# Hybrid attention block with adaptive modulation and a product-key expert layer

A Trainium2 kernel in Tile, and a series of changes to it. Each change is traced through the code, then its result is given.

The kernel normalises 256 tokens of width 2048, scales and shifts them by columns of `modc`, projects them in four groups `kg` of 512 input rows, runs two kinds of attention heads, adds the gated result to the residual and then applies a top-16 product-key expert layer. The modulation columns of group 0 come from `first_ada`: TensorE accumulates shift and scale products on single partitions of the PSUM bank `ada_ps`, ScalarE copies them to `rows`, and small matmuls with `strips` turn them into columns that VectorE adds to the bias in `cols`. Most large products split fp32 operands into `hi` and `lo` parts and add three matmuls in PSUM; some pieces run directly in fp32. Weights stream in by DMA through tagged tiles with a fixed number of slots. Semaphores are generated from each tile's reads and writes, and a slot passes on when every access to its holder is done.

## The inputs

The reference program's inputs, by name, type and shape:

~~~text
x: float32 [1, 256, 2048]
c: float32 [1, 2048]
w_ada: float32 [1, 2048, 12288]
b_ada: float32 [1, 12288]
w_in: float32 [1, 2048, 4160]
g_q_lat: float32 [1, 512]
g_kv_lat: float32 [1, 512]
w_uq: float32 [1, 512, 1536]
w_uk: float32 [1, 512, 1024]
w_uv: float32 [1, 512, 1024]
g_out_a: float32 [1, 1024]
g_out_b: float32 [1, 1024]
w_o: float32 [1, 2048, 2048]
ln1_g: float32 [1, 2048]
ln1_b: float32 [1, 2048]
w_pq: float32 [1, 2048, 2048]
sub_key_1: float32 [1, 128, 128]
sub_key_2: float32 [1, 128, 128]
u_table: float32 [1, 16384, 2048]
v_table: float32 [1, 16384, 2048]
ln2_g: float32 [1, 2048]
ln2_b: float32 [1, 2048]
~~~

## The kernel

This version passes the check below. Parts that the changes do not touch are left out, as marked.

~~~python
import itertools
from contextlib import ExitStack
import numpy as np
import concourse.bass as bass
import concourse.tile as tile
from concourse import mybir
from concourse._compat import with_exitstack
F32 = mybir.dt.float32
F32R = mybir.dt.float32r
BF16 = mybir.dt.bfloat16
U32 = mybir.dt.uint32
AF = mybir.ActivationFunctionType
ALU = mybir.AluOpType
AX = mybir.AxisListType
PSUM = bass.MemoryType.PSUM
DRAM = bass.MemoryType.DRAM
P = 128
T = 256
D = 2048
KC = D // P
NKEY = 128
HEADS = 8
TOPK = 16
ALPHA = 2.0 ** 0.25
NEG = -1.0e30
LOWEST = -3.4e38
C_IDENT, C_IOTA = 0, 128
C_COSA, C_SINA, C_COSB, C_SINB = 256, 288, 320, 384
C_NEGA, C_CNT, C_NEGB = 448, 832, 1216
C_END = 1600
V_BADA, V_GQ, V_GKV, V_GOUT = 0, 96, 100, 104
V_C = 120
V_END = 136
F32_PIECES = (3, 2, 2, 2)
PULLS = (2, 1, 1, 3, 0, 1, 1, 1, 3, 1, 0, 1)
PULL_WO = (2, 3, 0, 1, 1, 1, 1, 1, 0, 0, 1, 2)
WO_ORDER = ((0, 2), (0, 3), (1, 2), (1, 3), (1, 1), (0, 0), (1, 0), (0, 1), (2, 0), (2, 1), (2, 2), (2, 3))
IN_ORDER = (
# ... lines 39 to 43 left out
LT_SLOT = (8, 4)
RAW_RING = (0, 1, 2)
PULL_PQ = (4, 4, 0, 0, 2, 0, 0, 5, 6, 0, 2, 0)
Q_FIRST = 2
EARLY = 10.4
LATE = 6
PULL_U = (2.32, 2.23, 1.88, 1.67, 1.83, 2.15, 2.15, 2.41, 2.57, 2.53, 2.28, 2.75, 2.72, 3.19, 2.79, 3.42)
SH1, SC1, G1, SH2, SC2, G2 = 0, 16, 32, 48, 64, 80
@with_exitstack
def tile_hybrid_peer_block(ctx: ExitStack, tc: tile.TileContext, a, out):
    nc = tc.nc
    base = ctx.enter_context(tc.tile_pool(name="base", bufs=1))
    stream = ctx.enter_context(tc.tile_pool(name="stream", bufs=2))
    dram = ctx.enter_context(tc.tile_pool(name="dram", bufs=1, space=DRAM))
    psum = ctx.enter_context(tc.tile_pool(name="psum", bufs=2, space=PSUM))
    def bank(tag, name):
        return psum.tile([P, 512], F32, tag=tag, name=name, bufs=4 if tag == "mm" else 2)
    def banks8(name):
        return [bank(("mm", "mm", "mm", "mm", "tr", "tr", "sm", "sm")[i], f"{name}{i}") for i in range(8)]
    def bcast_row(dst, src_row):
        n = dst.shape[-1]
        nc.sync.dma_start(dst, bass.AP(tensor=src_row.tensor, offset=src_row.offset, ap=[[0, P], [1, n]]))
    def load_piece(src, name, pool=None):
        raw = (pool or stream).tile([P, 4, 512], F32, tag="raw", name=f"raw_{name}", bufs=1 if pool else 3)
        nc.sync.dma_start(raw, src)
        return raw
    ready = {}
    def prepare(src, name):
        ready[name] = piece(src, name)
    def piece(src, name, pool=None):
        if name in ready:
            return ready.pop(name)
        raw = load_piece(src, name, pool)
        parts = []
        for j in range(2):
            hi = stream.tile([P, 2, 512], F32R, tag="hi", name=f"hi_{name}_{j}", bufs=4)
            nc.scalar.copy(hi, raw[:, 2 * j:2 * j + 2, :])
            lo = stream.tile([P, 2, 512], F32R, tag="lo", name=f"lo_{name}_{j}", bufs=4)
            nc.vector.tensor_sub(lo, raw[:, 2 * j:2 * j + 2, :], hi.bitcast(F32))
            parts.append((hi, lo))
        return parts
    def natural_mm(pss, src, k0, name, first, last):
        for j, (hi, lo) in enumerate(piece(src, name)):
            for th in range(2):
                ts = slice(th * P, (th + 1) * P)
                for i in range(2):
                    k = k0 + 2 * j + i
                    mm3(pss[th], act_hi[:, k, ts], act_lo[:, k, ts], hi[:, i, :], lo[:, i, :],
                        start=first and j == 0 and i == 0, stop=last and j == 1 and i == 1)
    def transposed_mm(pss, src, k0, name, first, last):
        for j, (hi, lo) in enumerate(piece(src, name)):
            for e in range(4):
                es = slice(e * P, (e + 1) * P)
                for i in range(2):
                    k = k0 + 2 * j + i
                    mm3(pss[e], hi[:, i, es], lo[:, i, es], act_hi[:, k, :], act_lo[:, k, :],
                        start=first and j == 0 and i == 0, stop=last[e] and j == 1 and i == 1)
    def stacked_mm(pss, src, k0, name, first, last):
        for j, (hi, lo) in enumerate(piece(src, name)):
            hi, lo = (w.rearrange("p a (b n) -> p (a b) n", n=2 * P) for w in (hi, lo))
            for e in range(2):
                es = slice(e * P, (e + 1) * P)
                for i in range(4):
                    k = k0 + 4 * j + i
                    nc.tensor.matmul(pss[e], hi[:, i, es], act[:, k], start=first and j == 0 and i == 0, stop=False)
                    nc.tensor.matmul(pss[e][:, 1], lo[:, i, es], act_hi[:, k, :], start=False,
                                     stop=last and j == 1 and i == 3)
    def mm3(o, sh, sl, mh, ml, start, stop):
        nc.tensor.matmul(o, sh, mh, start=start, stop=False)
        nc.tensor.matmul(o, sh, ml, start=False, stop=False)
        nc.tensor.matmul(o, sl, mh, start=False, stop=stop)
    def natural_f32(pss, src, act, name):
        raw = stream.tile([P, 4, 512], F32, tag="raw", name=f"raw_{name}", bufs=3)
        nc.sync.dma_start(raw, src)
        for th in range(2):
            for i in range(4):
                nc.tensor.matmul(pss[th], act[:, i, th * P:(th + 1) * P], raw[:, i, :], start=i == 0, stop=i == 3)
    def transposed_f32(pss, src, act, name):
        raw = stream.tile([P, 4, 512], F32, tag="raw", name=f"raw_{name}", bufs=3)
        nc.sync.dma_start(raw, src)
        for e in range(4):
            for i in range(4):
                nc.tensor.matmul(pss[e][:, :T], raw[:, i, e * P:(e + 1) * P], act[:, i, :], start=i == 0, stop=i == 3)
    def split(hi, lo, src):
        nc.scalar.copy(hi, src)
        nc.vector.tensor_sub(lo, src, hi.bitcast(F32))
    uid = [0]
    last_rstd = [None]
    def rstd_of(pool, var, n, eps):
        uid[0] += 1
        ve = pool.tile([P, n], F32, tag=f"rs_ve{n}", name=f"rs_ve{uid[0]}", bufs=1)
        nc.vector.tensor_scalar(ve, var, eps, None, op0=ALU.add)
        r = pool.tile([P, n], F32, tag=f"rs_r{n}", name=f"rs_r{uid[0]}", bufs=4)
        nc.scalar.activation(r, ve, AF.Sqrt)
        nc.vector.reciprocal(r, r)
        t = pool.tile([P, n], F32, tag=f"rs_t{n}", name=f"rs_t{uid[0]}", bufs=1)
# ... lines 140 to 142 left out
        last_rstd[0] = nc.vector.tensor_mul(r, r, t)
        return r
    def ln_stats(pool, src, eps=1e-5):
        uid[0] += 1
        st = pool.tile([P, 4, 6], F32, tag="ln_st", name=f"ln_st{uid[0]}", bufs=2)
        for i in range(4):
            nc.vector.bn_stats(st[:, i, :], src[:, i * 512:(i + 1) * 512])
        mv = pool.tile([P, 2], F32, tag="ln_mv", name=f"ln_mv{uid[0]}", bufs=2)
        nc.vector.bn_aggr(mv, st)
        return mv, rstd_of(pool, mv[:, 1:2], 1, eps)
    def normalise(dst, src, mv, r):
        nc.vector.tensor_scalar(dst, src, mv[:, 0:1], r, op0=ALU.subtract, op1=ALU.mult)
    ident = base.tile([P, P], F32, name="ident")
    cols = base.tile([P, V_END], F32, name="cols")
    cb = base.tile([P, D], F32, name="cb")
    ones = base.tile([P, P], F32, tag="iota", name="ones")
    nc.vector.memset(ones, 1.0)
    modc = base.tile([P, 96], F32, name="modc")
    modh = base.tile([P, 96], F32, name="modh")
    act = base.tile([P, KC, 2, T], F32R, tag="act", name="act")
    act_hi, act_lo = act[:, :, 0, :], act[:, :, 1, :]
    x1_d = dram.tile([2, P, D], F32, name="x1_d")
    g_d = dram.tile([16, P, NKEY, 16], F32, name="g_d")
    row_d = dram.tile([D], F32, name="row_d")
    def ada(pool, tag, bufs, j):
        w = pool.tile([P, D], F32, tag=tag, name=f"ada{j}", bufs=bufs).rearrange("p (z n) -> p z n", z=2)
        nc.sync.dma_start(w, a["w_ada"][j].rearrange("p (z n) -> p z n", z=2))
        for z in range(2):
            nc.vector.scalar_tensor_tensor(w[:, z, :], w[:, z, :], 1.0, cb[:, z * 1024:(z + 1) * 1024], op0=ALU.mult,
                                           op1=ALU.mult, accum_out=(modc, modh)[z][:, j:j + 1])
    def ada_bias(j0, n):
        one = 1.0 if (SC1 <= j0 < G1 or SC2 <= j0 < G2) else 0.0
        m = modc[:, j0:j0 + n]
        nc.vector.tensor_add(m, m, modh[:, j0:j0 + n])
        nc.vector.scalar_tensor_tensor(m, m, one, cols[:, j0:j0 + n], op0=ALU.add, op1=ALU.add)
    def spread_row(pool, col0, dst):
        ps = bank("sm", "spread")
        nc.tensor.transpose(ps[:16, :P], modc[:, col0:col0 + 16], ident)
        rowt = pool.tile([16, P], F32, name="rowt")
        nc.scalar.copy(rowt, ps[:16, :P])
        nc.sync.dma_start(row_d.rearrange("(c p) -> c p", p=P), rowt)
        bcast_row(dst, row_d)
    def spread_cols(dst, src, name):
        for g in range(4):
            ps = bank("tr", f"{name}_ps{g}")
            for i in range(4):
                dg = stream.tile([P, 2, 512], F32, tag="lo", name=f"{name}_dg{g}_{i}", bufs=4)[:, 0, :P]
                nc.vector.tensor_scalar(dg, ident, src[:, 4 * g + i:4 * g + i + 1], None, op0=ALU.mult)
                nc.tensor.matmul(ps[:, i * P:(i + 1) * P], ones, dg, start=True, stop=True)
            nc.scalar.copy(dst[:, g * 512:(g + 1) * 512], ps)
    def scale_rows(dst, src, r):
        nc.scalar.activation(dst, src, AF.Identity, scale=r)
    with tc.tile_pool(name="front", bufs=1) as front:
        def ada_rest():
            for j in range(G1, SH2):
                ada(front, "ada", 2, j)
                yield
            ada_bias(G1, 16)
            for kg in range(4):
                for i in range(4):
                    for j0 in (SH2, SC2):
                        ada(front, "ada", 2, j0 + 4 * kg + i)
                        yield
                for j0 in (SH2, SC2):
                    ada_bias(j0 + 4 * kg, 4)
        rest = ada_rest()
        def ada_pull(n):
            for _ in range(n):
                next(rest, None)
        pss = {}
        def w_o_piece(step):
            n, kg = WO_ORDER[step]
            order = [k for m, k in WO_ORDER if m == n]
            if kg == order[0]:
                pss[n] = [bank("mm", f"wo_ps{n}_{th}") for th in range(2)]
            natural_mm(pss[n], a["w_o"][n, kg], 4 * kg, f"wo{n}_{kg}", kg == order[0], kg == order[3])
            if 4 <= step < 11:
                n, kg = WO_ORDER[step + 1]
                prepare(a["w_o"][n, kg], f"wo{n}_{kg}")
        with tc.tile_pool(name="mix", bufs=1) as mix, ExitStack() as attn_pool:
            proj = mix.tile([P, 2, 4096], F32, name="proj")
            xnT = mix.tile([P, KC, T], F32, tag="b16", name="xnT")
            xn = []
            nc.sync.dma_start(cols, a["cols"])
            nc.sync.dma_start(ident, a["consts"][:, C_IDENT:C_IDENT + P])
            for th in range(2):
                xt = mix.tile([P, D], F32, tag=f"xt{th}", name=f"xn{th}")
                nc.sync.dma_start(xt, a["x"][th])
                xn.append(xt)
            nc.scalar.activation(cols[:, V_C:V_C + KC], cols[:, V_C:V_C + KC], AF.Silu)
            ada_ps = bank("sm", "ada_ps")
            nc.vector.memset(ada_ps[:, :T], 0.0)
            strips = mix.tile([P, 2], F32, name="strips")
            nc.vector.memset(strips, 0.0)
            for g in range(4):
                nc.vector.memset(strips[32 * g:32 * g + 1, g // 2:g // 2 + 1], 1.0)
            early_pools = ExitStack()
            early_a = early_pools.enter_context(tc.tile_pool(name="early_a", bufs=1))
            early_b = early_pools.enter_context(tc.tile_pool(name="early_b", bufs=1))
            def first_load(half):
                ws = []
                for k0 in range(0, KC, 8 if half == 0 else 4):
                    for which in range(2):
                        if half == 0:
                            p, tag, bufs = ((front, "ada", 2), (early_a, "raw", 1), (early_b, "raw", 1))[
                                0 if k0 == 0 else 1 + which]
                        else:
                            p, tag, bufs = stream, ("hi", "lo")[which], 4
                        n = 8 if half == 0 else 4
                        w = p.tile([P, n, T], F32, tag=tag, name=f"ada0_{half}_{k0}_{which}", bufs=bufs)
                        nc.sync.dma_start(w, a["w_ada0"][half, which, k0 // 8, :, k0 % 8:k0 % 8 + n])
                        ws.append((which, k0, w))
                return ws
            def first_ada(half, ws):
                for (_, k0, w0), (_, _, w1) in zip(ws[::2], ws[1::2]):
                    for i in range(w0.shape[1]):
                        k = k0 + i
                        for which, w in enumerate((w0, w1)):
                            g = 64 * which + 32 * (i % 2)
                            nc.tensor.matmul(ada_ps[g:g + 1, :T], cols[:, V_C + k:V_C + k + 1], w[:, i, :], start=k < 2,
                                             stop=k >= KC - 2)
                if half == 0:
                    rows = mix.tile([P, 512], F32, tag="hmod", name="ada_rows0")
                else:
                    rows = stream.tile([P, 2, 512], F32, tag="lo", name="ada_rows1", bufs=4)[:, 0, :]
                nc.scalar.copy(rows[:, :T], ada_ps[:, :T])
                for i in range(2):
                    nc.tensor.matmul(ada_ps[:, T + 2 * i:T + 2 * i + 2], rows[:, i * P:(i + 1) * P], strips, start=True,
                                     stop=True)
                for which, (j0, one) in enumerate(((SH1, 0.0), (SC1, 1.0))):
                    j = j0 + 2 * half
                    nc.vector.scalar_tensor_tensor(modc[:, j:j + 2], ada_ps[:, T + which:T + 4:2], one,
                                                   cols[:, j:j + 2], op0=ALU.add, op1=ALU.add)
            ws0 = first_load(0)
            first = {}
            for n in range(3):
                first[0, n] = stream.tile([P, 4, 512], F32, tag="raw", name=f"raw_win0_{n}", bufs=3)
                nc.sync.dma_start(first[0, n][:, 0:2], a["w_in"][0, n, :, 0:2])
            ws1 = first_load(1)
            for n in range(3):
                nc.sync.dma_start(first[0, n][:, 2:4], a["w_in"][0, n, :, 2:4])
            for th in range(2):
                mv, r = ln_stats(mix, xn[th])
                normalise(xn[th], xn[th], mv, r)
                for g in range(4):
                    ps = bank("tr", f"xnT_ps{th}_{g}")
                    for i in range(4):
                        dc = 4 * g + i
                        nc.tensor.transpose(ps[:, i * P:(i + 1) * P], xn[th][:, dc * P:(dc + 1) * P], ident)
                    nc.scalar.copy(xnT[:, 4 * g:4 * g + 4, th * P:(th + 1) * P], ps.rearrange("p (c t) -> p c t", c=4))
            first_ada(0, ws0)
            def modulate(kg, h, kw, half):
                hs = slice(2 * half, 2 * half + 2)
                ks = slice(4 * kg + 2 * half, 4 * kg + 2 * half + 2)
                if kg == 0 and half == 1:
                    first_ada(1, ws1)
                for j0 in (SH1, SC1):
                    if kg > 0:
                        ada_bias(j0 + 4 * kg + 2 * half, 2)
                for i in range(2 * half, 2 * half + 2):
                    dc = 4 * kg + i
                    nc.scalar.activation(h[:, i, :], xnT[:, dc, :], AF.Identity, bias=modc[:, SH1 + dc:SH1 + dc + 1],
                                         scale=modc[:, SC1 + dc:SC1 + dc + 1])
                split(act_hi[:, ks, :], act_lo[:, ks, :], h[:, hs, :])
            def rotary_keys(kg, h, kw):
                for i in range(4):
                    g = 64 * (i % 2)
                    nc.tensor.matmul(kr_ps[g:g + 64, :T], kw[:, i, :], h[:, i, :], start=(kg == 0 and i < 2),
                                     stop=(kg == 3 and i >= 2))
            kr_ps = bank("sm", "kr_ps")
            def w_in_pieces(kg, ns, act):
                pss = [[bank("mm" if z < 2 else "tr", f"win_ps{kg}_{n}_{th}") for th in range(2)]
                       for z, n in enumerate(ns)]
                srcs = []
                for n in ns:
                    if (kg, n) in first:
                        srcs.append(first[kg, n])
                        continue
                    pool = RAW_RING[(8 * kg + n) % len(RAW_RING)] if kg < 3 else 0
                    pool = (None, early_a, early_b)[pool]
                    load = load_piece if n < F32_PIECES[kg] else piece
                    srcs.append(load(a["w_in"][kg, n], f"win{kg}_{n}", pool))
                for half in range(2):
                    for n, ps, src in zip(ns, pss, srcs):
                        for th in range(2):
                            ts = slice(th * P, (th + 1) * P)
                            for i in range(2 * half, 2 * half + 2):
                                if n < F32_PIECES[kg]:
                                    nc.tensor.matmul(ps[th], act[:, i, ts], src[:, i, :], start=i == 0, stop=i == 3)
                                else:
                                    hi, lo = src[half]
                                    k = 4 * kg + i
                                    mm3(ps[th], act_hi[:, k, ts], act_lo[:, k, ts], hi[:, i % 2, :], lo[:, i % 2, :],
                                        start=i == 0, stop=i == 3)
                for n, ps in zip(ns, pss):
                    for th in range(2):
                        dst = proj[:, th, n * 512:(n + 1) * 512]
                        if kg == 0:
                            nc.scalar.copy(dst, ps[th])
                        else:
                            nc.vector.tensor_add(dst, dst, ps[th])
            def ada_in(kg, m):
                j = (SH1, SC1)[m % 2] + 4 * kg + m // 2
                if m // 2 % 2 == 0:
                    return ada(front, "ada", 2, j)
                return ada(mix, f"xt{m % 2}", 1, j)
            def group_start(kg):
                h = mix.tile([P, 4, T], F32, tag="hmod", name=f"hmod{kg}")
                kw = mix.tile([P, 4, 64], F32, tag="kw", name=f"kw{kg}")
                nc.sync.dma_start(kw, a["w_kr"][kg])
                for half in range(2):
                    modulate(kg, h, kw, half)
                    if kg == 0 and half == 0:
                        spread_cols(cb, cols[:, V_C:V_C + KC], "c")
                return h, kw
            for kg in range(3):
                h, kw = group_start(kg)
# ... lines 360 to 370 left out
            attn = attn_pool.enter_context(tc.tile_pool(name="attn", bufs=1))
            cst = mix.tile([P, C_END - C_COSA], F32, name="cst")
            def cc(off, n):
                return cst[:, off - C_COSA:off - C_COSA + n]
            def t384(tag, name):
                return attn.tile([P, 384], F32, tag=tag, name=name, bufs=2)
            def rope(view, nh, half, c_cos, c_sin, name):
# ... lines 378 to 383 left out
                tmp = []
                for j, tag in enumerate(("sm", "e", "pt")):
                    t = t384(tag, f"rope_{name}{j}")
                    tmp.append(t[:, :2 * nh * half].rearrange("p (t h f) -> p t h f", t=2, h=nh))
# ... lines 388 to 393 left out
            def attend(qk_mm, scale, neg, cnt, v, o_cols, name):
# ... lines 395 to 397 left out
                mx = mix.tile([P, 4], F32, tag="mx", name=f"mx_{name}", bufs=2)
# ... lines 399 to 404 left out
                for th in range(2):
                    if cnt is None:
                        nc.scalar.activation(e[:, blk[th]], sm[:, blk[th]], AF.Exp, bias=mx[:, th:th + 1],
                                             scale=scale, accum_out=mx[:, 2 + th:3 + th])
                    else:
                        nc.scalar.activation(e[:, blk[th]], sm[:, blk[th]], AF.Exp, bias=mx[:, th:th + 1],
                                             scale=scale)
# ... lines 412 to 417 left out
                pt = t384("pt", f"pt_{name}")
                nc.scalar.copy(pt, pst[:, :384])
                pso = bank("sm", f"o_{name}")
                nc.tensor.matmul(pso[:, 0:128], pt[:, 0:128], v(0), start=True, stop=True)
                nc.tensor.matmul(pso[:, 128:256], pt[:, 128:256], v(0), start=True, stop=False)
                nc.tensor.matmul(pso[:, 128:256], pt[:, 256:384], v(1), start=False, stop=True)
                for th in range(2):
                    scale_rows(proj[:, th, o_cols], pso[:, th * P:(th + 1) * P], mx[:, 2 + th:3 + th])
            def head_t(src_cols, name, tag):
                ps = bank("tr", f"hT_{name}")
                for i in range(2):
                    for th in range(2):
                        c0 = src_cols + i * P
                        nc.tensor.transpose(ps[:, (2 * i + th) * P:(2 * i + th + 1) * P], proj[:, th, c0:c0 + P], ident)
                t = attn.tile([P, 2, T], F32, tag=tag, name=f"hT_{name}", bufs=2)
                nc.scalar.copy(t, ps.rearrange("p (h t) -> p h t", h=2))
                return t
            def row_norm(c0, n, name):
                ms = mix.tile([P, 2], F32, tag="ms", name=f"ms_{name}", bufs=2)
                for th in range(2):
                    nc.scalar.activation(junk[:, :n], proj[:, th, c0:c0 + n], AF.Square, accum_out=ms[:, th:th + 1])
                nc.vector.tensor_scalar(ms, ms, 1.0 / n, None, op0=ALU.mult)
                r = rstd_of(mix, ms, 2, 1e-6)
                done = last_rstd[0]
                for th in range(2):
                    if n == 1024 and th == 0:
                        nc.vector.tensor_scalar(proj[:, th, c0:c0 + n], proj[:, th, c0:c0 + n], r[:, th:th + 1], None,
                                                op0=ALU.mult)
                    else:
                        scale_rows(proj[:, th, c0:c0 + n], proj[:, th, c0:c0 + n], r[:, th:th + 1])
                return done
            def to_cols(lt, c0, gcol, name):
                for g in range(2):
# ... lines 451 to 456 left out
                    for i in range(2):
                        c = 2 * g + i
                        nc.scalar.activation(lt[:, c, :], ps[:, 2 * i * P:(2 * i + 2) * P], AF.Identity,
                                             scale=cols[:, gcol + c:gcol + c + 1])
            def to_operand(c0, slot, gcol, name):
                to_cols(lt_kv, c0, gcol, name)
                split(act_hi[:, slot:slot + 4, :], act_lo[:, slot:slot + 4, :], lt_kv)
            def natural(src, act, dst, name):
                pss = [bank("mm", f"{name}_ps{th}") for th in range(2)]
                if name in LAT_F32:
                    natural_f32(pss, src, act, name)
                else:
                    natural_mm(pss, src, LT_SLOT[act is lt_kv], name, True, True)
                for th in range(2):
                    nc.scalar.copy(dst[:, th, :], pss[th])
            def transposed(src, act, dst, name):
                pss = [bank("mm", f"{name}_ps{e}") for e in range(4)]
                if name in LAT_F32:
                    transposed_f32(pss, src, act, name)
                else:
                    transposed_mm([ps[:, :T] for ps in pss], src, LT_SLOT[act is lt_kv], name, True, [True] * 4)
                for e in range(4):
                    nc.scalar.copy(dst[:, e, :], pss[e][:, :T])
            xa = mix.tile([P, D], F32, tag="xt0", name="vb")
            vb = xa.rearrange("p (t n) -> p t n", t=2)
            xb = mix.tile([P, D], F32, tag="xt1", name="qr_lt")
# ... lines 483 to 485 left out
            qk4 = mix.tile([P, KC, T], F32, tag="b16", name="qk4")
            qn, kn, qrT, lt_q = (qk4[:, 4 * j:4 * j + 4, :] for j in range(4))
            def latents():
                w_in_pieces(3, (6, 7), hmod3)
                ada_pull(PULLS[0])
                krd = mix.tile([P, 2, 2, 64], F32, tag="kw", name="krd")
                krT = attn.tile([P, T], F32, name="krT")
                nc.scalar.copy(krT, kr_ps[:, :T])
                both = attn.tile([P, 64], F32, name="both")
                nc.vector.tensor_add(both, ident[:, 0:64], ident[:, 64:128])
                for th in range(2):
                    nc.tensor.matmul(kr_ps[:, 256 + th * 64:320 + th * 64], krT[:, th * P:(th + 1) * P], both, start=True,
                                     stop=True)
                    nc.scalar.copy(krd[:, th, 0, :], kr_ps[:, 256 + th * 64:320 + th * 64])
# ... lines 500 to 515 left out
            def heads_a_in(hp):
                return head_t(hp * 256, f"q{hp}", "qT"), head_t(1024 + hp * 256, f"k{hp}", "kT")
            def heads_a(hp, qkT=None):
                qT, kT = qkT or heads_a_in(hp)
                for i in range(2):
                    h = 2 * hp + i
                    def qk(ps):
                        nc.tensor.matmul(ps[:, 0:128], qT[:, i, 0:128], kT[:, i, 0:128], start=True, stop=True)
                        nc.tensor.matmul(ps[:, 128:384], qT[:, i, 128:256], kT[:, i, :], start=True, stop=True)
                    attend(qk, 128.0 ** -0.5, cc(C_NEGA, 384), cc(C_CNT, 384),
                           lambda kb: proj[:, kb, 2048 + h * P:2048 + (h + 1) * P],
                           slice(h * P, (h + 1) * P), f"a{h}")
            def heads_b(h):
                i = h % 4
                def qk(ps):
                    rs = slice(64 * (h % 2), 64 * (h % 2) + 64)
                    nc.tensor.matmul(ps[:, 0:128], qn[:, i, 0:128], kn[:, i, 0:128], start=True, stop=False)
                    nc.tensor.matmul(ps[:, 0:128], qrT[rs, h // 2, 0:128], krT[rs, 0:128], start=False, stop=True)
                    nc.tensor.matmul(ps[:, 128:384], qn[:, i, 128:256], kn[:, i, :], start=True, stop=False)
                    nc.tensor.matmul(ps[:, 128:384], qrT[rs, h // 2, 128:256], krT[rs, :], start=False, stop=True)
                attend(qk, 192.0 ** -0.5, cc(C_NEGB, 384), None, lambda kb: vb[:, kb, h * P:(h + 1) * P],
                       slice(1024 + h * P, 1024 + (h + 1) * P), f"b{h}")
            def rope_a(n):
                rope(proj[:, :, n * 512:(n + 1) * 512].rearrange("p t (h e) -> p t h e", h=4), 4, 16,
                     C_COSA, C_SINA, f"a{n}")
# ... lines 541 to 592 left out
        with tc.tile_pool(name="res", bufs=1) as res:
            r1 = res.tile([P, 2, D], F32, name="r1")
            for th in range(2):
                nc.sync.dma_start(r1[:, th, :], a["x"][th])
            g1b = res.tile([P, D], F32, name="g1b")
            spread_cols(g1b, modc[:, G1:G1 + KC], "g1")
            lng = res.tile([P, D], F32, name="lng")
            lnb = res.tile([P, D], F32, name="lnb")
            st1 = res.tile([P, 2, 4, 6], F32, name="st1")
            st2 = res.tile([P, 2, 4, 6], F32, name="st2")
            def residual(n, th, ps):
                cs = slice(n * 512, (n + 1) * 512)
                tmp = res.tile([P, 512], F32, tag="wo_t", name=f"wo_t{n}_{th}", bufs=2)
                nc.vector.tensor_mul(tmp, ps, g1b[:, cs])
                nc.vector.scalar_tensor_tensor(r1[:, th, cs], r1[:, th, cs], ALPHA, tmp, op0=ALU.mult, op1=ALU.add)
                nc.vector.bn_stats(st1[:, th, n, :], r1[:, th, cs])
# ... lines 609 to 619 left out
            kept = [res.tile([P, 4, 2, 512], F32R, tag=f"kept{j}", name=f"kept{j}") for j in range(2)]
            parts = []
            for kg in range(4):
                raw = stream.tile([P, 4, 512], F32, tag="raw", name=f"raw_wo3_{kg}", bufs=3)
                nc.sync.dma_start(raw, a["w_o"][3, kg])
                for j in range(2):
                    if kg < 2:
                        hi, lo = kept[kg][:, 2 * j], kept[kg][:, 2 * j + 1]
                    else:
                        hi = stream.tile([P, 2, 512], F32R, tag="hi", name=f"hi_wo3_{kg}_{j}", bufs=4)
                        lo = stream.tile([P, 2, 512], F32R, tag="lo", name=f"lo_wo3_{kg}_{j}", bufs=4)
                    split(hi, lo, raw[:, 2 * j:2 * j + 2, :])
                    parts.append((hi, lo))
            def last_columns(th):
                ps = bank("mm", f"wo_ps3_{th}")
                ts = slice(th * P, (th + 1) * P)
                for k in range(KC):
                    hi, lo = parts[k // 2]
                    mm3(ps, act_hi[:, k, ts], act_lo[:, k, ts], hi[:, k % 2, :], lo[:, k % 2, :], start=k == 0,
                        stop=k == KC - 1)
                residual(3, th, ps)
            chain = []
            def norm_of(st, name):
                mv = res.tile([P, 2], F32, tag="mv", name=f"mv_{name}", bufs=4)
                nc.vector.bn_aggr(mv, st)
                r = rstd_of(res, mv[:, 1:2], 1, 1e-5)
                nm = res.tile([P, 1], F32, tag="nm", name=f"nm_{name}", bufs=4)
                chain.append(nc.vector.tensor_scalar(nm, mv[:, 0:1], r, -1.0, op0=ALU.mult, op1=ALU.mult))
                return mv, r, nm
            def affine(th):
                last_columns(th)
                mv, r, _ = norm_of(st1[:, th], f"r1_{th}")
                for n in range(4):
                    xc = r1[:, th, n * 512:(n + 1) * 512]
                    cs = slice(n * 512, (n + 1) * 512)
                    nc.vector.scalar_tensor_tensor(xc, xc, mv[:, 0:1], lng[:, cs], op0=ALU.subtract, op1=ALU.mult)
                    nc.vector.scalar_tensor_tensor(xc, xc, r, lnb[:, cs], op0=ALU.mult, op1=ALU.add)
                    nc.vector.bn_stats(st2[:, th, n, :], xc)
                nc.sync.dma_start(x1_d[th], r1[:, th])
                return norm_of(st2[:, th], f"x1_{th}")
            xT = res.tile([P, KC, T], F32, tag="kept0", name="xT")
            def to_xT(th, r, nm):
                ts = slice(th * P, (th + 1) * P)
                for n in range(4):
                    xc2 = res.tile([P, 512], F32, tag="xc2", name=f"xc2_{th}_{n}", bufs=3)
                    nc.scalar.activation(xc2, r1[:, th, n * 512:(n + 1) * 512], AF.Identity, bias=nm, scale=r)
                    ps = bank("tr", f"h2_ps{th}_{n}")
                    for i in range(4):
                        nc.tensor.transpose(ps[:, i * P:(i + 1) * P], xc2[:, i * P:(i + 1) * P], ident)
                    nc.scalar.copy(xT[:, 4 * n:4 * n + 4, ts], ps.rearrange("p (c t) -> p c t", c=4))
            def to_h2(kg):
                h = res.tile([P, 4, T], F32, tag="h2", name=f"h2_{kg}", bufs=1)
                for i in range(4):
                    dc = 4 * kg + i
                    nc.scalar.activation(h[:, i, :], xT[:, dc, :], AF.Identity, bias=modc[:, SH2 + dc:SH2 + dc + 1],
                                         scale=modc[:, SC2 + dc:SC2 + dc + 1])
                split(act_hi[:, 4 * kg:4 * kg + 4, :], act_lo[:, 4 * kg:4 * kg + 4, :], h)
# ... lines 677 to 682 left out
            with tc.issue_after(chain[3].ins):
                to_xT(1, r, nm)
                zero = res.tile([P, 512], BF16, name="zero")
                nc.vector.memset(zero, 0.0)
                q_ps = banks8("wpq_ps")
                def w_pq_piece(n, kg):
                    transposed_mm([q_ps[2 * n + e // 2][:, e % 2 * T:(e % 2 + 1) * T] for e in range(4)],
                                  a["w_pq"][n, kg], 4 * kg, f"wpq{n}_{kg}", False,
                                  [kg == 3 and e % 2 == 1 for e in range(4)])
# ... lines 692 to 706 left out
    with tc.tile_pool(name="back", bufs=1) as back:
        def w_tile(c, name):
            return back.tile([P, 4, T], F32, tag=f"W{c % 16}", name=name)
        W = [None] * 32
# ... lines 711 to 727 left out
        with tc.tile_pool(name="sel", bufs=1) as sel:
            iota = base.tile([P, P], F32, tag="iota", name="iota")
            nc.sync.dma_start(iota, a["consts"][:, C_IOTA:C_IOTA + P])
            sk = []
            for s in range(2):
                skt = sel.tile([P, P], F32, name=f"sk{s}")
                nc.sync.dma_start(skt, a["sub_keys"][s])
                sk.append(skt)
            i1n = sel.tile([P, T], F32, name="i1n")
            i1T = sel.tile([P, T], F32, name="i1T")
            i2T = sel.tile([P, T], F32, name="i2T")
            gT = sel.tile([P, T], F32, name="gT")
            def top16(src, vals, idxs, n, name):
                tmp = sel.tile([P, 256], F32, tag="mr", name=f"mr_{name}", bufs=1)
                nc.vector.max(vals[:, 0:8], src)
                nc.vector.match_replace(tmp[:, :n], vals[:, 0:8], src, LOWEST)
                nc.vector.max(vals[:, 8:16], tmp[:, :n])
                nc.vector.max_index(idxs[:, 0:8], vals[:, 0:8], src)
                nc.vector.max_index(idxs[:, 8:16], vals[:, 8:16], tmp[:, :n])
            tv = [sel.tile([P, 2, HEADS, TOPK], F32, name=f"tv{th}") for th in range(2)]
            ti = [sel.tile([P, 2, HEADS, TOPK], U32, name=f"ti{th}") for th in range(2)]
            qT = []
            def axis_top(g):
                for th in range(2):
# ... lines 752 to 755 left out
                    s4 = sel.tile([P, 512], F32, tag="s4", name=f"s4_{th}_{g}", bufs=2)
# ... lines 757 to 761 left out
            def pair_top(th):
                ts = slice(th * P, (th + 1) * P)
                v = tv[th]
                fi = sel.tile([P, 2, HEADS, TOPK], F32, tag="fi", name=f"fi{th}")
                nc.vector.tensor_copy(fi, ti[th])
                cv = sel.tile([P, HEADS, TOPK], F32, tag="cv", name=f"cv{th}")
                ci = sel.tile([P, HEADS, TOPK], U32, tag="ci", name=f"ci{th}")
                cand = sel.tile([P, HEADS, 80], F32, tag="cand", name=f"cand{th}")
# ... lines 770 to 779 left out
                res = sel.tile([P, 3, HEADS, TOPK], F32, tag="res", name=f"res{th}")
                pf, over, row, col = [sel.tile([P, HEADS, TOPK], F32, tag=f"pos{j}", name=f"pos{th}_{j}")
                                      for j in range(4)]
                low, shifted, part = [sel.tile([P, HEADS, TOPK], U32, tag=f"au{j}", name=f"au{th}_{j}")
# ... lines 784 to 797 left out
                for s in range(2):
                    af = (row, col)[s]
                    for hh in range(2):
                        hs = slice(4 * hh, 4 * hh + 4)
                        eq = sel.tile([P, NKEY, 16], F32, tag="stg", name=f"eq{th}_{s}_{hh}", bufs=2)
# ... lines 803 to 814 left out
                gs = sel.tile([P, HEADS], F32, tag="gs", name=f"gs{th}")
# ... lines 816 to 826 left out
            def scatter(th, on_vector):
                for tb in range(8 * th, 8 * th + 8):
                    stg = sel.tile([P, NKEY, 16], F32, tag="stg", name=f"stg{tb}", bufs=2)
                    for b in range(4):
                        ps = bank(("sm", "tr")[b % 2], f"g_ps{tb}_{b}")
                        o1 = sel.tile([P, 4, P], F32, tag="o1", name=f"o1_{tb}_{b}", bufs=2)
# ... lines 833 to 841 left out
                        for q in range(4):
                            t = tb * 16 + b * 4 + q
                            o2 = sel.tile([P, P], F32, tag="o2", name=f"o2_{t}", bufs=4)
# ... lines 845 to 849 left out
                    nc.sync.dma_start(g_d[tb], stg)
            def mixed(first, second, ratio):
                spent = [0.0, 0.0]
                gens = [first, second]
                while gens[0] is not None or gens[1] is not None:
                    j = 1 if gens[0] is None or (gens[1] is not None and spent[1] < ratio * spent[0]) else 0
                    c = next(gens[j], None)
                    if c is None:
                        gens[j] = None
                    else:
                        spent[j] += c
                        yield c
            def puller(work):
                left = [0.0]
                def pull(budget):
                    left[0] += budget
                    while left[0] > 0:
                        c = next(work, None)
                        if c is None:
                            return
                        left[0] -= c
                return pull
# ... lines 872 to 889 left out
        with tc.tile_pool(name="val", bufs=1) as val:
            y = val.tile([P, 2, D], F32, name="y")
            gates = [None]
            def v_weights(c):
                if c % 2 == 0:
                    gates[0] = val.tile([P, 16, 8, 16], F32, tag="gl", name=f"gl{c}", bufs=1)
                    nc.sync.dma_start(gates[0], g_d[:, :, 4 * c:4 * c + 8, :].rearrange("b p i t -> p b i t"))
                i0 = c % 2 * 4
                wv = W[c].rearrange("p i (b t) -> p b i t", b=16)
                nc.vector.tensor_mul(wv, wv, gates[0][:, :, i0:i0 + 4, :])
                whi = val.tile([P, 4, T], F32R, tag="whi", name=f"whi{c}", bufs=2)
                wlo = val.tile([P, 4, T], F32R, tag="wlo", name=f"wlo{c}", bufs=2)
                split(whi, wlo, W[c])
                return whi, wlo
# ... lines 904 to 924 left out
            for c in range(16, 32):
# ... lines 926 to 933 left out
                if c in (26, 28):
                    th = (c - 26) // 2
                    x1 = stream.tile([P, D], F32, tag="raw", name=f"x1_{th}", bufs=3)
# ... lines 937 to 940 left out
            rows = base.tile([P, 2, D], F32, tag="act", name="ln2_rows")
# ... lines 942 to 944 left out
            for i in range(LATE):
                raw = stream.tile([P, 4, 512], F32, tag="raw", name=f"raw_late{i}", bufs=3)
                nc.sync.dma_start(raw, a["v"][P - LATE + i])
                sub = []
                for j in range(2):
                    if i < 4:
                        hi = back.tile([P, 2, 512], F32R, tag=f"W{4 * i + 2 * j}", name=f"hi_late{i}_{j}")
                        lo = back.tile([P, 2, 512], F32R, tag=f"W{4 * i + 2 * j + 1}", name=f"lo_late{i}_{j}")
                    else:
                        hi = stream.tile([P, 2, 512], F32R, tag="hi", name=f"hi_late{i}_{j}", bufs=4)
                        lo = stream.tile([P, 2, 512], F32R, tag="lo", name=f"lo_late{i}_{j}", bufs=4)
# ... lines 956 to 958 left out
            root = val.tile([P, 1], F32, name="root")
            nc.scalar.activation(root, gates[0][:, 0, 0, 0:1], AF.Sqrt)
            for th in range(2):
                ts = slice(th * P, (th + 1) * P)
                yt = y[:, th]
                st = val.tile([P, 4, 6], F32, tag="ln_st", name=f"fin_st{th}", bufs=2)
                for n in range(4):
# ... lines 966 to 973 left out
                    tmp = val.tile([P, 512], F32, tag="fin_t", name=f"fin_t{th}_{n}", bufs=2)
# ... lines 975 to 977 left out
                mv = val.tile([P, 2], F32, tag="ln_mv", name=f"fin_mv{th}", bufs=2)
                nc.vector.bn_aggr(mv, st)
                z = stream.tile([P, 4, 512], F32, tag="raw", name=f"fin_z{th}", bufs=3)
# ... lines 981 to 1009 left out
    def tiles(w, n):
        k, m = w.shape
        return np.ascontiguousarray(w.reshape(k // 512, 4, P, m // n, n).transpose(0, 3, 2, 1, 4))
# ... lines 1013 to 1041 left out
def kernel(**inputs):
    import concourse.bacc as _bacc
    from concourse.bass_utils import run_bass_kernel_spmd as _run
    arrays = _layout({k: np.asarray(v) for k, v in inputs.items()})
    nc = _bacc.Bacc("TRN2", target_bir_lowering=False, num_devices=1)
    aps = {k: nc.dram_tensor(f"in_{k}_dram", v.shape, mybir.dt.from_np(v.dtype), kind="ExternalInput").ap()
           for k, v in arrays.items()}
    out = nc.dram_tensor("out_0_dram", (1, T, D), F32, kind="ExternalOutput").ap()
    with tile.TileContext(nc) as tc:
        tile_hybrid_peer_block(tc, aps, out)
    r = _run(nc, [{f"in_{k}_dram": v for k, v in arrays.items()}], core_ids=[0])
    return r.results[0]["out_0_dram"]
~~~

## The check

Each version is built for the chip and then run in the instruction-level simulator with its race detector on. The run must end, and the outputs must be finite and agree with the reference within bounds. A version can fail by a data race (a PSUM bank conflict among them), a semaphore race, a deadlock, NaN or inf, wrong values, a read of memory that it has not written, or a refusal by the build. The simulator fills memory that was never written with NaN and refuses most reads of bytes that still belong to an earlier tile. Tile gives a tile its slot at its first write; tiles of one tag take their slots in the order in which the code first writes them, while other ready work may be reordered; a deadlock over slots is found when the kernel is built.

## Change 1, to the kernel above

~~~diff
--- before.py
+++ after.py
@@ -235,7 +235,7 @@
             strips = mix.tile([P, 2], F32, name="strips")
             nc.vector.memset(strips, 0.0)
             for g in range(4):
-                nc.vector.memset(strips[32 * g:32 * g + 1, g // 2:g // 2 + 1], 1.0)
+                nc.vector.memset(strips[32 * g:32 * g + 1, :], 1.0)
             early_pools = ExitStack()
             early_a = early_pools.enter_context(tc.tile_pool(name="early_a", bufs=1))
             early_b = early_pools.enter_context(tc.tile_pool(name="early_b", bufs=1))
~~~

The memset loop over `strips` now writes 1.0 into both columns on partitions 0, 32, 64 and 96, instead of into column `g // 2` alone. Two things are to be checked: whether each column of `strips` sums only the `ada_ps` partitions that belong to its own `which`, and whether the slice `ada_ps[:, T + which:T + 4:2]` delivers the shift sums to SH1 and the scale sums to SC1 of `modc`.

`g = 64 * which + 32 * (i % 2)` puts the shift products of `which` 0 on partitions 0 and 32 of `ada_ps[:, :T]` and the scale products of `which` 1 on partitions 64 and 96. The copy to `rows` carries all four rows. Each of the two matmuls then sums over 128 partitions, weighted by a column of `strips`. Those weights are now 1.0 at 0, 32, 64 and 96 in column 0 and in column 1 alike, so both output columns hold shift plus scale.

The matmul for `i` writes columns `T + 2 * i` and `T + 2 * i + 1`. The slice takes T and T + 2 for `which` 0, T + 1 and T + 3 for `which` 1. That addressing is right, but the two columns of each pair are equal.

`modc` columns 0 to 3 therefore receive shift + scale + bias, and columns 16 to 19 receive 1 + shift + scale + bias. `modulate` applies them to `dc` 0 to 3 of `xnT`, so every projection takes in finite but wrong activations.

Verdict: it gives wrong values.

Result: the version gave wrong values.

~~~text
output 0 (1, 256, 2048): relative error 4.599e-01 (under 2e-2 is asked for); farthest at (0, 30, 19): -6.973199367523193 for 9.430073738098145
~~~

## Change 2, to the kernel above

~~~diff
--- before.py
+++ after.py
@@ -290,15 +290,11 @@
                         dc = 4 * g + i
                         nc.tensor.transpose(ps[:, i * P:(i + 1) * P], xn[th][:, dc * P:(dc + 1) * P], ident)
                     nc.scalar.copy(xnT[:, 4 * g:4 * g + 4, th * P:(th + 1) * P], ps.rearrange("p (c t) -> p c t", c=4))
-            first_ada(0, ws0)
             def modulate(kg, h, kw, half):
                 hs = slice(2 * half, 2 * half + 2)
                 ks = slice(4 * kg + 2 * half, 4 * kg + 2 * half + 2)
-                if kg == 0 and half == 1:
-                    first_ada(1, ws1)
                 for j0 in (SH1, SC1):
-                    if kg > 0:
-                        ada_bias(j0 + 4 * kg + 2 * half, 2)
+                    ada_bias(j0 + 4 * kg + 2 * half, 2)
                 for i in range(2 * half, 2 * half + 2):
                     dc = 4 * kg + i
                     nc.scalar.activation(h[:, i, :], xnT[:, dc, :], AF.Identity, bias=modc[:, SH1 + dc:SH1 + dc + 1],
~~~

Both calls of `first_ada` are removed, and `modulate` now calls `ada_bias` for every `kg`, 0 included. Two things are to be checked: whether the `modc` and `modh` columns that `ada_bias` reads for `kg` 0 have been written by then, and whether the slots of `ada_ps` and of the tiles in `ws0` and `ws1`, now without readers, are freed for later tiles.

`modc` and `modh` are plain tiles of `base` with no memset. Their writers are `first_ada`, the `accum_out` of `ada`, and `ada_bias` itself. The first iteration of the `kg` loop enters `group_start(0)`, whose `modulate` for half 0 calls `ada_bias(0, 2)`, and `nc.vector.tensor_add(m, m, modh[:, j0:j0 + n])` reads columns 0 and 1 of both tiles. Of the lines before that point only parts of `IN_ORDER` and of `rstd_of` and the line of `LAT_F32` are left out, and no printed one calls `ada`: `rest` is only a generator there, and `ada_in` is only defined. An `ada` call also multiplies by `cb`, which `spread_cols(cb, cols[:, V_C:V_C + KC], "c")` fills after this half. With `first_ada` gone, the addition reads `modc` columns that no instruction has written.

`ada_ps` keeps one memset as its only access, and each tile of `ws0` and `ws1` keeps one DMA. A release waits on a tile's accessors, so the `sm`, `ada`, `raw`, `hi` and `lo` slots come free once those writes land. The slots hold; the first `ada_bias` does not.

Verdict: it reads memory that it has not written, or goes out of bounds.

Result: the version read memory that it had not written, or went out of bounds.

~~~text
RuntimeError: Attempt to read data for sbuf tensor modc_71 (id: 10) accessed memory that's uninitialized
~~~

## Change 3, to the kernel above

~~~diff
--- before.py
+++ after.py
@@ -231,11 +231,11 @@
                 xn.append(xt)
             nc.scalar.activation(cols[:, V_C:V_C + KC], cols[:, V_C:V_C + KC], AF.Silu)
             ada_ps = bank("sm", "ada_ps")
-            nc.vector.memset(ada_ps[:, :T], 0.0)
+            nc.vector.memset(ada_ps, 0.0)
             strips = mix.tile([P, 2], F32, name="strips")
             nc.vector.memset(strips, 0.0)
             for g in range(4):
-                nc.vector.memset(strips[32 * g:32 * g + 1, g // 2:g // 2 + 1], 1.0)
+                nc.vector.memset(strips[32 * g:32 * g + 1, :], 1.0)
             early_pools = ExitStack()
             early_a = early_pools.enter_context(tc.tile_pool(name="early_a", bufs=1))
             early_b = early_pools.enter_context(tc.tile_pool(name="early_b", bufs=1))
@@ -254,24 +254,18 @@
                         ws.append((which, k0, w))
                 return ws
             def first_ada(half, ws):
-                for (_, k0, w0), (_, _, w1) in zip(ws[::2], ws[1::2]):
-                    for i in range(w0.shape[1]):
-                        k = k0 + i
-                        for which, w in enumerate((w0, w1)):
-                            g = 64 * which + 32 * (i % 2)
-                            nc.tensor.matmul(ada_ps[g:g + 1, :T], cols[:, V_C + k:V_C + k + 1], w[:, i, :], start=k < 2,
-                                             stop=k >= KC - 2)
-                if half == 0:
-                    rows = mix.tile([P, 512], F32, tag="hmod", name="ada_rows0")
-                else:
-                    rows = stream.tile([P, 2, 512], F32, tag="lo", name="ada_rows1", bufs=4)[:, 0, :]
-                nc.scalar.copy(rows[:, :T], ada_ps[:, :T])
-                for i in range(2):
-                    nc.tensor.matmul(ada_ps[:, T + 2 * i:T + 2 * i + 2], rows[:, i * P:(i + 1) * P], strips, start=True,
-                                     stop=True)
+                for which, k0, w in ws:
+                    for i in range(w.shape[1]):
+                        k, g = k0 + i, 32 * (i % 4)
+                        nc.tensor.matmul(ada_ps[g:g + 1, which * T:(which + 1) * T], cols[:, V_C + k:V_C + k + 1], w[:, i, :],
+                                         start=k < 4, stop=k >= KC - 4)
+                rows = mix.tile([P, 512], F32, tag="hmod", name=f"ada_rows{half}")
+                nc.scalar.copy(rows, ada_ps)
+                for i in range(4):
+                    nc.tensor.matmul(ada_ps[:, 2 * i:2 * i + 2], rows[:, i * P:(i + 1) * P], strips, start=True, stop=True)
                 for which, (j0, one) in enumerate(((SH1, 0.0), (SC1, 1.0))):
                     j = j0 + 2 * half
-                    nc.vector.scalar_tensor_tensor(modc[:, j:j + 2], ada_ps[:, T + which:T + 4:2], one,
+                    nc.vector.scalar_tensor_tensor(modc[:, j:j + 2], ada_ps[:, 4 * which:4 * which + 4:2], one,
                                                    cols[:, j:j + 2], op0=ALU.add, op1=ALU.add)
             ws0 = first_load(0)
             first = {}
~~~

`first_ada` now puts shift and scale sums in the two column halves of `ada_ps`, on four partitions each, and takes `rows` from tag `hmod` in both halves. Two things are to be checked: whether the `start` flags of one `which` leave the other's open sums in the same bank and quadrant intact, and whether `ada_rows1` can get the `hmod` slot while `h` of `kg` 0 is in use.

`ada_ps` is one 2 KiB bank, with shift in columns 0 to 255 and scale in 256 to 511, both on partitions 0, 32, 64 and 96. `ws0` runs shift `k` 0 to 7, scale 0 to 7, then shift 8 to 15. The Trainium skill ("PSUM — Partial Sum Buffer") says that a starting matmul clears the written bits of the whole bank in its quadrants. The scale starts at `k` 0 to 3 so clear the shift bits, and shift `k` 8 to 11 overwrite the sums of 0 to 7. That is a fault which would show in a run.

Tag `hmod` of `mix` has one slot. `ada_rows0` leaves it after its four matmuls, and `hmod0` takes it in half 0 of `modulate`. In half 1, `first_ada(1, ws1)` must write `ada_rows1`, which waits for `hmod0`. `hmod0` still awaits its activations for `i` 2 and 3, whose bias and scale are `modc` columns 2, 3, 18 and 19. Those columns come from matmuls that read `ada_rows1`. The circle closes while the kernel is built, before any sum is computed.

Verdict: it deadlocks.

Result: the version deadlocked.

~~~text
DeadlockException: Deadlock detected!
Tile ada_rows1_359 (needed by I-360, InstTensorCopy from kernel.py::263) is waiting for a slot of tag 'hmod' of pool 'mix' (bufs=1); all of that tag's slots are held by hmod0_264.
Tile raw_win0_3_425 (needed by I-426, InstDMACopy from kernel.py::68) is waiting for a slot of tag 'raw' of pool 'stream' (bufs=3); all of that tag's slots are held by raw_win0_0_114, raw_win0_1_116, raw_win0_2_118.
Tile raw_win0_7_593 (needed by I-594, InstDMACopy from kernel.py::68) is waiting for a slot of tag 'raw' of pool 'early_a' (bufs=1); all of that tag's slots are held by raw_win0_4_467.
Tile kw1_634 (needed by I-635, InstDMACopy from kernel.py::346) is waiting for a slot of tag 'kw' of pool 'mix' (bufs=1); all of that tag's slots are held by kw0_265.
[cut]
~~~

## Change 4, to the kernel above

~~~diff
--- before.py
+++ after.py
@@ -265,13 +265,12 @@
                     rows = mix.tile([P, 512], F32, tag="hmod", name="ada_rows0")
                 else:
                     rows = stream.tile([P, 2, 512], F32, tag="lo", name="ada_rows1", bufs=4)[:, 0, :]
-                nc.scalar.copy(rows[:, :T], ada_ps[:, :T])
-                for i in range(2):
-                    nc.tensor.matmul(ada_ps[:, T + 2 * i:T + 2 * i + 2], rows[:, i * P:(i + 1) * P], strips, start=True,
-                                     stop=True)
+                nc.scalar.copy(rows, ada_ps)
+                for i in range(4):
+                    nc.tensor.matmul(ada_ps[:, 2 * i:2 * i + 2], rows[:, i * P:(i + 1) * P], strips, start=True, stop=True)
                 for which, (j0, one) in enumerate(((SH1, 0.0), (SC1, 1.0))):
                     j = j0 + 2 * half
-                    nc.vector.scalar_tensor_tensor(modc[:, j:j + 2], ada_ps[:, T + which:T + 4:2], one,
+                    nc.vector.scalar_tensor_tensor(modc[:, j:j + 2], ada_ps[:, 4 * which:4 * which + 4:2], one,
                                                    cols[:, j:j + 2], op0=ALU.add, op1=ALU.add)
             ws0 = first_load(0)
             first = {}
~~~

`first_ada` now copies all 512 columns of `ada_ps`, runs four `strips` matmuls into columns 0 to 7, and reads `modc` inputs from there. Two things are to be checked: whether every column of `ada_ps` has been written when `nc.scalar.copy(rows, ada_ps)` reads it, and whether `ada_ps[:, 4 * which:4 * which + 4:2]` holds the sums that the accumulating matmuls left on partitions `64 * which` and up.

`nc.vector.memset(ada_ps[:, :T], 0.0)` clears columns 0 to 255 of the 512-column bank. In `first_ada(0, ws0)` every accumulating matmul writes `ada_ps[g:g + 1, :T]`, again inside those 256 columns. The next access is `nc.scalar.copy(rows, ada_ps)`, over all 512. Nothing has written columns 256 to 511 on any partition by then; the `strips` matmuls follow the copy and write columns 0 to 7 only. Half of what the copy reads was never written, and the read is refused there.

The `strips` matmul for `i` fills columns `2 * i` and `2 * i + 1`. For `which` 0 the slice takes columns 0 and 2, which are partitions 0 and 32 summed, the shift. For `which` 1 it takes columns 4 and 6, made from `rows[:, 256:512]`, the unwritten half. The scale sums of partitions 64 and 96 stand in columns 1 and 3 instead, so SC1 would be wrong too. This second fault lies behind the copy, which is met first.

Verdict: it reads memory that it has not written, or goes out of bounds.

Result: the version read memory that it had not written, or went out of bounds.

~~~text
RuntimeError: Attempt to read data for psum tensor ada_ps_92 (id: 1) accessed memory that's partially uninitialized
~~~

## Change 5, to the kernel above

~~~diff
--- before.py
+++ after.py
@@ -341,11 +341,15 @@
                             nc.scalar.copy(dst, ps[th])
                         else:
                             nc.vector.tensor_add(dst, dst, ps[th])
+            first = {}
             def ada_in(kg, m):
                 j = (SH1, SC1)[m % 2] + 4 * kg + m // 2
-                if m // 2 % 2 == 0:
+                where = (m // 2 % 2) if kg else (0, 2, 1, 0)[m // 2]
+                if where == 0:
                     return ada(front, "ada", 2, j)
-                return ada(mix, f"xt{m % 2}", 1, j)
+                if where == 1:
+                    return ada(mix, f"xt{m % 2}", 1, j)
+                return ada((early_a, early_b)[m % 2], "raw", 1, j)
             def group_start(kg):
                 h = mix.tile([P, 4, T], F32, tag="hmod", name=f"hmod{kg}")
                 kw = mix.tile([P, 4, 64], F32, tag="kw", name=f"kw{kg}")
~~~

`first` is rebound to an empty dict after `w_in_pieces` is defined, and `ada_in` gains a placement in `early_a` and `early_b` for `kg` 0. Two things are to be checked: whether the `raw` tiles that `w_in_pieces` then loads for `kg` 0 get slots without waiting on later work, and whether `ada_in` still fills each needed `modc` column from a tile whose pool is open.

`w_in_pieces` looks `first` up when called, after the rebinding, so `n` 0, 1 and 2 of `kg` 0 go through `load_piece` and fetch the same `a["w_in"][0, n]` whole. `RAW_RING` sends them to `stream`, `early_a` and `early_b`. The three `raw` slots of `stream` hold tiles whose only accesses are now two DMA writes each, so they come free when these land. `early_a` and `early_b` hold the `k0` 8 tiles of `ws0`; their last readers are the matmuls of `first_ada(0, ws0)`, ahead of `group_start(0)`. Each load waits on earlier work alone. A later `raw` tile of these two pools waits in turn for the matmuls of `n` 1 or 2, which read no later tile.

For `kg` 1 and above, `where` is `m // 2 % 2`: 0 gives `front` with `ada`, 1 gives `mix` with `xt`, exactly what the removed test chose, with the same `j`. The `kg` 0 columns, 0 to 3 and 16 to 19, are written by the two `first_ada` calls before the activations read them. `front` and `mix` enclose the loop, and `w_in_pieces` draws on `early_a` and `early_b` for every `kg` below 3, so each pool named is open.

Verdict: it passes the check.

Result: the version passed the check.

## Change 6, to the kernel above

~~~diff
--- before.py
+++ after.py
@@ -231,11 +231,11 @@
                 xn.append(xt)
             nc.scalar.activation(cols[:, V_C:V_C + KC], cols[:, V_C:V_C + KC], AF.Silu)
             ada_ps = bank("sm", "ada_ps")
-            nc.vector.memset(ada_ps[:, :T], 0.0)
+            nc.vector.memset(ada_ps, 0.0)
             strips = mix.tile([P, 2], F32, name="strips")
             nc.vector.memset(strips, 0.0)
             for g in range(4):
-                nc.vector.memset(strips[32 * g:32 * g + 1, g // 2:g // 2 + 1], 1.0)
+                nc.vector.memset(strips[32 * g:32 * g + 1, :], 1.0)
             early_pools = ExitStack()
             early_a = early_pools.enter_context(tc.tile_pool(name="early_a", bufs=1))
             early_b = early_pools.enter_context(tc.tile_pool(name="early_b", bufs=1))
@@ -265,13 +265,12 @@
                     rows = mix.tile([P, 512], F32, tag="hmod", name="ada_rows0")
                 else:
                     rows = stream.tile([P, 2, 512], F32, tag="lo", name="ada_rows1", bufs=4)[:, 0, :]
-                nc.scalar.copy(rows[:, :T], ada_ps[:, :T])
-                for i in range(2):
-                    nc.tensor.matmul(ada_ps[:, T + 2 * i:T + 2 * i + 2], rows[:, i * P:(i + 1) * P], strips, start=True,
-                                     stop=True)
+                nc.scalar.copy(rows, ada_ps)
+                for i in range(4):
+                    nc.tensor.matmul(ada_ps[:, 2 * i:2 * i + 2], rows[:, i * P:(i + 1) * P], strips, start=True, stop=True)
                 for which, (j0, one) in enumerate(((SH1, 0.0), (SC1, 1.0))):
                     j = j0 + 2 * half
-                    nc.vector.scalar_tensor_tensor(modc[:, j:j + 2], ada_ps[:, T + which:T + 4:2], one,
+                    nc.vector.scalar_tensor_tensor(modc[:, j:j + 2], ada_ps[:, 4 * which:4 * which + 4:2], one,
                                                    cols[:, j:j + 2], op0=ALU.add, op1=ALU.add)
             ws0 = first_load(0)
             first = {}
~~~

`ada_ps` is cleared whole, `strips` gets ones in both columns, and `first_ada` copies 512 columns, runs four `strips` matmuls and reads from columns 0 to 7. Two things are to be checked: whether the scale sums stand in `ada_ps[:, T:]`, where the matmuls for `i` 2 and 3 take them, and whether the partitions summed by `strips` for `i` 0 and 1 hold shift sums only.

The accumulating loop of `first_ada` is untouched: its output is `ada_ps[g:g + 1, :T]`, with `g = 64 * which + 32 * (i % 2)`. Both `which` therefore write columns 0 to 255, and columns 256 to 511 keep the zeros of `nc.vector.memset(ada_ps, 0.0)`. The `strips` matmuls for `i` 2 and 3 take `rows[:, 256:512]`, all zero, and leave zeros in columns 4 to 7. For `which` 1 the slice reads columns 4 and 6, so SC1 becomes 1 + 0 + bias, without its scale sums. In half 1 the upper columns are still zero, since the first half's `strips` results went to columns 0 to 7.

For `i` 0 and 1, `strips` now weighs partitions 0, 32, 64 and 96 with 1.0 in both columns. Partitions 0 and 32 carry shift, 64 and 96 carry scale. Columns 0 and 2 so hold shift plus scale, and SH1 takes that.

Every byte read has been written and all values are finite, but `modc` columns 0 to 3 and 16 to 19 are wrong for the first four chunks of `xnT`.

Verdict: it gives wrong values.

Result: the version gave wrong values.

~~~text
output 0 (1, 256, 2048): relative error 4.532e-01 (under 2e-2 is asked for); farthest at (0, 115, 141): -2.1563243865966797 for 15.964677810668945
~~~

## Change 7, on top of change 5

~~~diff
--- before.py
+++ after.py
@@ -231,11 +231,11 @@
                 xn.append(xt)
             nc.scalar.activation(cols[:, V_C:V_C + KC], cols[:, V_C:V_C + KC], AF.Silu)
             ada_ps = bank("sm", "ada_ps")
-            nc.vector.memset(ada_ps[:, :T], 0.0)
+            nc.vector.memset(ada_ps, 0.0)
             strips = mix.tile([P, 2], F32, name="strips")
             nc.vector.memset(strips, 0.0)
             for g in range(4):
-                nc.vector.memset(strips[32 * g:32 * g + 1, g // 2:g // 2 + 1], 1.0)
+                nc.vector.memset(strips[32 * g:32 * g + 1, :], 1.0)
             early_pools = ExitStack()
             early_a = early_pools.enter_context(tc.tile_pool(name="early_a", bufs=1))
             early_b = early_pools.enter_context(tc.tile_pool(name="early_b", bufs=1))
@@ -254,24 +254,18 @@
                         ws.append((which, k0, w))
                 return ws
             def first_ada(half, ws):
-                for (_, k0, w0), (_, _, w1) in zip(ws[::2], ws[1::2]):
-                    for i in range(w0.shape[1]):
-                        k = k0 + i
-                        for which, w in enumerate((w0, w1)):
-                            g = 64 * which + 32 * (i % 2)
-                            nc.tensor.matmul(ada_ps[g:g + 1, :T], cols[:, V_C + k:V_C + k + 1], w[:, i, :], start=k < 2,
-                                             stop=k >= KC - 2)
-                if half == 0:
-                    rows = mix.tile([P, 512], F32, tag="hmod", name="ada_rows0")
-                else:
-                    rows = stream.tile([P, 2, 512], F32, tag="lo", name="ada_rows1", bufs=4)[:, 0, :]
-                nc.scalar.copy(rows[:, :T], ada_ps[:, :T])
-                for i in range(2):
-                    nc.tensor.matmul(ada_ps[:, T + 2 * i:T + 2 * i + 2], rows[:, i * P:(i + 1) * P], strips, start=True,
-                                     stop=True)
+                for which, k0, w in ws:
+                    for i in range(w.shape[1]):
+                        k, g = k0 + i, 32 * (i % 4)
+                        nc.tensor.matmul(ada_ps[g:g + 1, which * T:(which + 1) * T], cols[:, V_C + k:V_C + k + 1], w[:, i, :],
+                                         start=k < 4, stop=k >= KC - 4)
+                rows = mix.tile([P, 512], F32, tag="hmod", name=f"ada_rows{half}")
+                nc.scalar.copy(rows, ada_ps)
+                for i in range(4):
+                    nc.tensor.matmul(ada_ps[:, 2 * i:2 * i + 2], rows[:, i * P:(i + 1) * P], strips, start=True, stop=True)
                 for which, (j0, one) in enumerate(((SH1, 0.0), (SC1, 1.0))):
                     j = j0 + 2 * half
-                    nc.vector.scalar_tensor_tensor(modc[:, j:j + 2], ada_ps[:, T + which:T + 4:2], one,
+                    nc.vector.scalar_tensor_tensor(modc[:, j:j + 2], ada_ps[:, 4 * which:4 * which + 4:2], one,
                                                    cols[:, j:j + 2], op0=ALU.add, op1=ALU.add)
             ws0 = first_load(0)
             first = {}
~~~

`first_ada` now gives shift and scale each a column half of `ada_ps`, spreads `k` over four partitions, and takes `rows` from tag `hmod` in both halves. Two things are to be checked: whether `ada_rows1` can be given the single `hmod` slot between the two `modulate` halves of `kg` 0, and whether partial sums of one `which` survive the `start` matmuls of the other in `ada_ps`.

Pool `mix` has `bufs=1`, so tag `hmod` has one slot, first written by `ada_rows0`, `hmod0` and `ada_rows1` in that order. `ada_rows0` goes after its four `strips` matmuls, and the activations of half 0 give the slot to `hmod0`. Half 1 begins with `first_ada(1, ws1)`, where `nc.scalar.copy(rows, ada_ps)` needs the slot for `ada_rows1`. `hmod0` cannot be released: its activations for `i` 2 and 3 are still to come, and they read `modc` columns 2, 3, 18 and 19. The only source of these by then is the `scalar_tensor_tensor` of this `first_ada`, fed by matmuls on `ada_rows1`. One slot, each tile waiting for the other: the build finds the deadlock.

`ws1` alternates shift and scale in steps of four `k`, in one bank and the same four quadrants. By the Trainium skill ("PSUM — Partial Sum Buffer"), the scale matmuls with `start=k < 4` clear the shift columns' written bits, so shift `k` 4 to 7 overwrite 0 to 3. That fault needs a run, and the build stops before one.

Verdict: it deadlocks.

Result: the version deadlocked.

~~~text
DeadlockException: Deadlock detected!
Tile ada_rows1_359 (needed by I-360, InstTensorCopy from kernel.py::263) is waiting for a slot of tag 'hmod' of pool 'mix' (bufs=1); all of that tag's slots are held by hmod0_264.
Tile win_ps0_3_0_429 (needed by I-441, InstMatmult from kernel.py::112) is waiting for a slot of tag 'mm' of pool 'psum' (bufs=4); all of that tag's slots are held by win_ps0_0_0_371, win_ps0_0_1_372, win_ps0_1_0_373, win_ps0_1_1_374.
Tile raw_win0_4_473 (needed by I-474, InstDMACopy from kernel.py::68) is waiting for a slot of tag 'raw' of pool 'early_a' (bufs=1); all of that tag's slots are held by raw_win0_1_379.
Tile raw_win0_5_515 (needed by I-516, InstDMACopy from kernel.py::68) is waiting for a slot of tag 'raw' of pool 'early_b' (bufs=1); all of that tag's slots are held by raw_win0_2_381.
[cut]
~~~
